# A change to a kernel

A Trainium2 kernel in Tile. Each change is traced through the code before it is run; then its result is given, and at the end why.

## The inputs

From the reference program:

~~~python
D_MODEL = 1024
BATCH = 1
SEQ = 512
DEPTH = 2
N_MIXERS = 3
POOL_WINDOWS = (2, 4, 8, 16)
POOL_GROUPS = len(POOL_WINDOWS)
POOL_GROUP_DIM = D_MODEL // POOL_GROUPS
SGU_CHUNK = 128
SGU_WIDTH = D_MODEL
SGU_HEAD_DIM = 128
SGU_HEADS = SGU_WIDTH // SGU_HEAD_DIM
MLA_HEADS = 16
MLA_Q_LORA = 256
MLA_KV_LORA = 128
MLA_NOPE = 128
MLA_ROPE = 64
MLA_V = 128
ROPE_THETA = 10000.0
Q_BLOCK = 128
D_FF = 4 * D_MODEL
RMS_EPS = 1e-6
LN_EPS = 1e-5
MAX_POS_OFFSET = 4096
N_POOL_LAYERS = len(range(0, DEPTH, N_MIXERS))
N_SGU_LAYERS = len(range(1, DEPTH, N_MIXERS))
N_MLA_LAYERS = len(range(2, DEPTH, N_MIXERS))
kernel_name = 'hybrid_pool_sgu_mla_decoder'
~~~

The reference program's inputs, by name, type and shape:

~~~text
x: float32 [1, 512, 1024]
c: float32 [1, 1024]
positions: int32 [1, 512]
ada_w: float32 [2, 1024, 6144]
ada_b: float32 [2, 6144]
norm_mix_g: float32 [2, 1024]
norm_mlp_g: float32 [2, 1024]
pool_w: float32 [1, 4, 256, 256]
pool_scale: float32 [1, 1024]
sgu_w_in: float32 [1, 1024, 2048]
sgu_ln_g: float32 [1, 1024]
sgu_ln_b: float32 [1, 1024]
sgu_w_s: float32 [1, 8, 128, 128]
sgu_b_s: float32 [1, 8, 128]
sgu_w_out: float32 [1, 1024, 1024]
mla_w_dq_dkv: float32 [0, 1024, 448]
mla_q_norm_g: float32 [0, 256]
mla_kv_norm_g: float32 [0, 128]
mla_w_uq: float32 [0, 256, 3072]
mla_w_ukv: float32 [0, 128, 4096]
mla_w_o: float32 [0, 2048, 1024]
mlp_w1: float32 [2, 1024, 4096]
mlp_w2: float32 [2, 4096, 1024]
final_g: float32 [1024]
~~~

## The kernel

This version passes the check below. Parts that the changes do not touch are left out, as marked.

~~~python
from contextlib import ExitStack
import concourse.bass as bass
import concourse.tile as tile
from concourse import mybir
from concourse._compat import with_exitstack
F32 = mybir.dt.float32
F32R = mybir.dt.float32r
AF = mybir.ActivationFunctionType
ALU = mybir.AluOpType
PSUM = bass.MemoryType.PSUM
PE = mybir.EngineType.PE
P = 128
D = 1024
S = 512
KD = D // P
NT = S // P
HEADS = 8
RMS_EPS = 1e-6
LN_EPS = 1e-5
SWEEP = 7
LATE = 5
PAD = 8
UNDER = 16
RESET = 48
LEAD = 4
EX = 12
EXW, EXE, EXP, LAG, AHEAD = 3, 1.8, 61, 3, 5
LINE = 128
V_C, V_ADAB, V_MIX, V_MLP, V_N = 0, 8, 104, 120, 136
def c_sc(n, k):
    return 24 * n + 2 * k
def c_sh(n, k):
    return 24 * n + 2 * k + 1
def c_g(n, k):
    return 24 * n + 16 + k
LOADS = """
    x m20 ag2 m22 m21 m23 gt11 pw2 gt10 m12 m10 m13 m11 m33 ag0 m01 pw1 m02 m00 m03 m32 m30 ag3 pw0 m31
    n11 pw3 raw0 n00 n21 n01 raw1
"""
WORK = """
# ... lines 41 to 46 left out
GM = [0, 2, 3]
GT = [1]
BUSY = {"rowc": 10, "gm2": 7, "win2": 3, "gm3": 2, "rb": 2, "sweep": 4}
EARLY = 2
@with_exitstack
def decoder_kernel(ctx: ExitStack, tc: tile.TileContext, xtok, vecs, rows, fgrow, ada0, adag, ada1, pool_w, w1s, w1f, w1b, w2, w_v, w_u, w_o, wsT, lnp, bs, out):
    nc = tc.nc
    V, A, G, T = nc.vector, nc.scalar, nc.gpsimd, nc.tensor
    ctx.enter_context(tc.manual_schedule(engines={PE}))
    big = ctx.enter_context(tc.tile_pool(name="big", bufs=1))
    w4 = ctx.enter_context(tc.tile_pool(name="w4", bufs=3))
    wts = ctx.enter_context(tc.tile_pool(name="wts", bufs=5))
    cp = ctx.enter_context(tc.tile_pool(name="cp", bufs=1))
    sm = ctx.enter_context(tc.tile_pool(name="sm", bufs=3))
    ps = ctx.enter_context(tc.tile_pool(name="ps", bufs=4, space=PSUM))
    xz = ctx.enter_context(tc.tile_pool(name="xz", bufs=4, space=PSUM))
    ALL = slice(None)
    tok = [slice(P * t, P * t + P) for t in range(NT)]
    def shift(pool, words):
        if words % LINE:
            pool.tile([P, words % LINE], F32, name="shift", tag=f"shift{len(shifts)}", bufs=1)
            shifts.append(words)
    shifts = []
    def f32(t):
        return t.bitcast(F32)
    def bank(name, pool=None):
        pool = pool or ps
        return pool.tile([P, S], F32, name=name, tag="mm" if pool is ps else "xz")
    vec = cp.tile([P, V_N], F32, name="vec")
    nc.sync.dma_start(vec, vecs)
    ones = cp.tile([P, P], F32, name="ones")
    V.memset(ones, 1.0)
    mhalf = cp.tile([P, 4], F32, name="mhalf")
    G.memset(mhalf, -0.5)
    ident = cp.tile([P, P], F32, name="ident")
    G.memset(ident, 0.0)
    G.affine_select(out=ident, in_=ident, compare_op=ALU.not_equal, fill=1.0, base=0, pattern=[[-1, P]], channel_multiplier=1)
    mods = [cp.tile([P, 48], F32, name=f"mods{i}") for i in range(2)]
    scl = [[cp.tile([P, KD], F32, name=f"scl{i}{n}") for n in range(2)] for i in range(2)]
    late = []
    def slot(tag, shape, name, dt=F32):
        pool = big if tag in ("P0", "P1", "P2", "P3", "R0", "R1", "R2", "S6", "S7") else late[0]
        return pool.tile(shape, dt, name=name, tag=tag)
    def hparts(tags):
        return [slot(t, [P, 2, 2, S], "hb", F32R) for t in tags]
# ... lines 92 to 95 left out
    cb = big.tile([P, D], F32, name="cb", tag="cb")
    gbs = [big.tile([P, D], F32, name="gb", tag="gb")]
    def X(t):
        return x_[t // 2][:, t % 2]
    def H(k, c):
        return h_[k // 2][:, 0, k % 2, c], h_[k // 2][:, 1, k % 2, c]
    def H2(k, c):
        return h_[k // 2][:, 0, :, c], h_[k // 2][:, 1, :, c]
    shift(sm, 64)
    def mod(i, c):
        return mods[i][:, c : c + 1]
    def raw4(src, name="raw"):
        r = w4.tile([P, D], F32, name=name, tag="w4")
        nc.sync.dma_start(r, src)
        return r
    def wtile(tag, dt=F32R):
        return wts.tile([P, D + 64], dt, name=tag, tag=tag)
    def wpair(at=0):
        return tuple(wtile(tag)[:, at : at + D] for tag in ("wh", "wl"))
    def split(r, n=1, at=0):
        h, l = wpair(at)
        for q in range(n):
            c = slice(D // n * q, D // n * (q + 1))
            A.activation(h[:, c], r[:, c], AF.Copy)
            V.tensor_tensor(l[:, c], r[:, c], f32(h[:, c]), ALU.subtract)
        return h, l
    def cut(hl_, *ix):
        return hl_[0][ix], hl_[1][ix]
    def mm3(o, w, m, first, last, two={}, **kw):
        (wh, wl), (mh, ml) = w, m
        for q, (a, b) in enumerate(((wl, mh), (wh, ml), (wh, mh))):
            at = two.get(q)
            for c in (slice(0, at), slice(at, None)) if at else (ALL,):
                T.matmul(o[:, c], a, b[:, c], start=first and q == 0 and not c.start, stop=last and q == 2 and c.stop is None, **kw)
    def finish_mods(i, b, pm):
        V.tensor_tensor(mods[i][:, 2 * b : 2 * b + 2], pm, vec[:, V_ADAB + 48 * i + 2 * b : V_ADAB + 48 * i + 2 * b + 2], ALU.add)
        n, q = divmod(b, 12)
        if q < 8:
            g0 = (V_MIX, V_MLP)[n] + 8 * i + q
            V.scalar_tensor_tensor(scl[i][n][:, q : q + 1], mod(i, 2 * b), 1.0, vec[:, g0 : g0 + 1], ALU.add, ALU.mult)
    pmv = {}
    def ada_tile(i, t, src, get):
        r = get()
        nc.sync.dma_start(r, src)
        ada_column(i, t, r)
    def ada_column(i, t, r, keep=lambda ins: ins):
        b, j = divmod(t, 2)
        if j == 0:
            pmv[i, b] = sm.tile([P, 2], F32, name="pmv", tag="pmv")
        keep(V.scalar_tensor_tensor(r, r, 1.0, cb, ALU.mult, ALU.mult, accum_out=pmv[i, b][:, j : j + 1]))
        if j == 1:
            finish_mods(i, b, pmv.pop((i, b)))
    def get4():
        return w4.tile([P, D], F32, name="ada", tag="w4")
    def ada_pair(i, b, src, tag):
        r = slot(tag, [P, 2, D], "ada")
        nc.sync.dma_start(r, src.rearrange("q p c -> p q c"))
        pm = sm.tile([P, 2], F32, name="pmv", tag="pmv")
        for j in range(2):
            V.scalar_tensor_tensor(r[:, j], r[:, j], 1.0, cb, ALU.mult, ALU.mult, accum_out=pm[:, j : j + 1])
        finish_mods(i, b, pm)
    dram = ctx.enter_context(tc.tile_pool(name="dram", bufs=1, space=bass.MemoryType.DRAM))
    def spread_cols(cols, name):
        po = bank("pb")[0:KD, 0:P]
        T.transpose(po, cols, ident)
        r = sm.tile([KD, P], F32, name="line", tag="line", bufs=1)
        A.activation(r, po, AF.Copy)
        line = dram.tile([KD, P], F32, name=name)
        G.dma_start(line, r)
        gbs[:] = [big.tile([P, D], F32, name="gb", tag="gb")]
        G.dma_start(gbs[0], line.rearrange("(o k) p -> o (k p)", o=1).to_broadcast([P, D]))
    xd = {}
    def spill(h):
        xd[h] = dram.tile([P, 2, D], F32, name=f"xd{h}")
        G.dma_start(xd[h], x_[h])
    def reload(h, tag):
        x_[h] = slot(tag, [P, 2, D], f"x{h}")
        nc.sync.dma_start(x_[h], xd[h])
    def power(v, n):
        r = sm.tile([P, n], F32, name="rr", tag=f"rr{n}")
        G.tensor_tensor(r, v, mhalf[:, 0:n], ALU.pow)
        return r
    def rsqrt(src, mul, eps, n):
        v = sm.tile([P, n], F32, name="rv", tag=f"rv{n}")
        V.tensor_scalar(v, src, mul, eps, ALU.mult, ALU.add)
        return power(v, n)
    with (
        tc.tile_pool(name="st", bufs=1) as st,
        tc.tile_pool(name="st2", bufs=2) as st2,
        tc.manual_schedule(engines={mybir.EngineType.DVE, mybir.EngineType.Activation, mybir.EngineType.SP}),
    ):
        row = st.tile([P, D], F32, name="row")
        for r in range(3):
            (nc.sync, nc.scalar)[r > 0].dma_start(row[32 * r : 32 * r + 1], rows[r : r + 1])
        W = P + 16
        band = st.tile([P, 2, 4, W], F32, name="band")
# ... lines 192 to 198 left out
        edge = st.tile([P, 16], F32, name="edge")
        for t in range(16):
            V.memset(edge[:, t : t + 1], 1.0 / (t + 1))
        def edges():
            for g in range(4):
                win = 2 << g
                m = band[:, 0, g, : win - 1]
                V.scalar_tensor_tensor(m, edge[:, : win - 1], float(win), m, ALU.mult, ALU.mult)
            m = band.rearrange("p n g w -> p (n g) w")[:, :, 0:P]
            V.tensor_tensor(m, m, ident.unsqueeze(1).to_broadcast([P, 8, P]), ALU.subtract)
        ss = cp.tile([P, NT], F32, name="ss")
        sqs = {e: st.tile([P, D], F32, name=f"sq{j}") for j, e in enumerate((V, A))}
        def squares(out, t, c, on):
            j = sqs[on][:, 0 : c.stop - c.start]
            if on is A:
                A.activation(j, X(t)[:, c], AF.Square, scale=D**-0.5, accum_out=out)
            else:
                V.scalar_tensor_tensor(j, X(t)[:, c], 1.0 / D, X(t)[:, c], ALU.mult, ALU.mult, accum_out=out)
        ca = st.tile([P, KD], F32, name="ca")
        A.activation(ca, vec[:, V_C : V_C + KD], AF.Silu)
        cab = st.tile([P, KD, P], F32, name="cab")
        psb = st.tile([P, D], F32, name="psb")
        def busy(name, o, what=None):
            what = cab.rearrange("p k c -> p (k c)") if what is None else what
            n = min(256, what.shape[-1])
            for _ in range(BUSY.get(name, 0)):
                T.matmul(o[:, 0:n], ones, what[:, 0:n], start=True, stop=True)
        def spread_row(o, r, f):
            for n in range(2):
                pc = bank("pc")
                if (r, n) == (0, 0):
                    busy("rowc", pc, ones)
                T.matmul(pc, ones[32 * r : 32 * r + 1, :], row[32 * r : 32 * r + 1, S * n : S * n + S], start=True, stop=True)
                A.activation(o[:, S * n : S * n + S], pc, f)
        bandr = st.tile([P, NT, 4, W], F32, name="bandr")
        rt = []
        def rms():
            v0 = sm.tile([P, NT], F32, name="rv4", tag="rv4")
            V.tensor_scalar(v0, ss, RMS_EPS, None, ALU.add)
            rt.append(power(v0, NT))
        def bands():
            for t in range(NT):
                A.activation(bandr[:, t], band[:, 1 if t else 0], AF.Copy, scale=rt[0][:, t : t + 1])
        slots = [(w4, "w4")] * 3 + [(wts, "wh"), (wts, "wl")] * 5
        tiles, taken, nslot = {}, {tag: [] for tag in ("w4", "wh", "wl")}, [0]
        queue = LOADS.split()
        pw = st.tile([P, KD, 256], F32, name="pw")
        def places(name):
            kind = name.rstrip("0123456789")
            if kind == "n" and int(name[1]) > 1:
                return slots[0:1]
            return [slots[(nslot[0] + j) % len(slots)] for j in range({"ag": 2, "m": 1, "gt": 1, "n": 1}.get(kind, 0))]
        def load(name):
            kind, d = name.rstrip("0123456789"), [int(c) for c in name if c.isdigit()]
            for j, (pool, tag) in enumerate(places(name)):
                r = pool.tile([P, D], F32, name="ada", tag=tag) if pool is w4 else wtile(tag, F32)[:, 0:D]
# ... lines 255 to 267 left out
        def loads():
            def free(pool, tag):
                bufs = 3 if pool is w4 else 5
                return len(taken[tag]) < bufs or taken[tag][-bufs]
            while queue and all(free(*at) for at in places(queue[0])):
                load(queue.pop(0))
        def take(name, j=0):
            r, tag, n = tiles.pop((name, j))
            taken[tag][n] = True
            return r
        def column(name, out):
            r = take(name)
            V.scalar_tensor_tensor(r, r, 1.0, cb, ALU.mult, ALU.mult, accum_out=out)
        b0 = st.tile([P, KD], F32, name="b0")
        pm4 = [sm.tile([P, 4], F32, name="pm4", tag=f"pm4{g}", bufs=1) for g in range(4)]
        pmg = [sm.tile([P, 2], F32, name="pmg", tag=f"pmg{g}", bufs=1) for g in range(4)]
        def m(g, j):
            column(f"m{g}{j}", pm4[g][:, j : j + 1])
        def fin(g):
            win = 2 << g
            c, k = slice(4 * g, 4 * g + 4), slice(2 * g, 2 * g + 2)
            V.tensor_tensor(mods[0][:, c], pm4[g], vec[:, V_ADAB + c.start : V_ADAB + c.stop], ALU.add)
            V.scalar_tensor_tensor(scl[0][0][:, k], mods[0][:, c.start : c.stop : 2], 1.0, vec[:, V_MIX + k.start : V_MIX + k.stop], ALU.add, ALU.mult)
            sh = mods[0][:, c.start + 1 : c.stop : 2]
            V.scalar_tensor_tensor(b0[:, k], sh, win * (1.0 / win), sh, ALU.mult, ALU.subtract)
        pgs, dgs = {}, {}
        def gm(g):
            po = pgs[g] = bank("pg", xz)[:, 0:256]
            busy(f"gm{g}", po)
            for j in range(2):
                r = take(f"ag{g}", j).rearrange("p (k c) -> p k c", k=4)
                for k in range(4):
                    T.matmul(po, cab[:, 4 * j + k], r[:, k], start=(j + k == 0), stop=False)
            T.matmul(po, ones[32:33, :], row[32:33, 256 * g : 256 * g + 256], start=False, stop=True)
        def gt(g, j):
            column(f"gt{g}{j}", pmg[g][:, j : j + 1])
        def gc(g):
            pm = pmg[g]
            dg = dgs[g] = st2.tile([P, 2, P], F32, name="dgg", tag="dgg")
            V.tensor_tensor(pm, pm, vec[:, V_ADAB + c_g(0, 2 * g) : V_ADAB + c_g(0, 2 * g) + 2], ALU.add)
            for j in range(2):
                A.activation(dg[:, j], ident, AF.Copy, scale=pm[:, j : j + 1])
        def bc(g):
            pgs[g] = bank("pg", xz)[:, 0:256]
            T.matmul(pgs[g], ones, dgs.pop(g), start=True, stop=True)
        def we(g):
            gp = st2.tile([P, 256], F32, name="gp", tag="gp")
            V.tensor_tensor(gp, pgs.pop(g), psb[:, 256 * g : 256 * g + 256], ALU.mult)
            c = slice(2 * g, 2 * g + 2)
            V.tensor_tensor(pw[:, c], pw[:, c], gp.unsqueeze(1).to_broadcast([P, 2, 256]), ALU.mult)
        pqs, pds, pos = {}, {}, {}
        def windows(g):
            for k in (2 * g, 2 * g + 1):
                po = pqs[k] = bank("pq")
                if k % 2 == 0:
                    busy(f"win{g}", po)
                for t in range(NT):
                    n = P if t == NT - 1 else W
                    T.matmul(po[:, P * t : P * t + n], X(t)[:, P * k : P * k + P], bandr[:, t, g, 0:n], start=(t == 0), stop=(t == NT - 1), skip_group_check=True)
        def pooled(g):
            for k in (2 * g, 2 * g + 1):
                pds[k] = st2.tile([P, S], F32, name="pd", tag=f"pd{k % 2}")
                A.activation(pds[k], pqs.pop(k), AF.Identity, bias=b0[:, k : k + 1], scale=scl[0][0][:, k : k + 1])
        def product(g):
            for h in range(2):
                po = pos[g, h] = bank("po", xz).rearrange("p (t c) -> p t c", t=2)
                for q in range(2):
                    t = 2 * h + q
                    for j in range(2):
                        T.matmul(po[:, q], pds[2 * g + j][:, P * t : P * t + P], pw[:, 2 * g + j], start=(j == 0), stop=(j == 1))
        def xf(k):
            return h32[k // 4][:, k % 4]
        ssg = st.tile([P, NT, 4], F32, name="ssg")
        def add(g, h):
            c = slice(256 * g, 256 * g + 256)
            V.tensor_tensor(x_[h][:, :, c], x_[h][:, :, c], pos.pop((g, h)), ALU.add)
        def sums_of(g, t, on=A):
            squares(ssg[:, t, g : g + 1], t, slice(256 * g, 256 * g + 256), on)
        pxs = {}
        def turn(g):
            for k in (2 * g, 2 * g + 1):
                pxs[k] = bank("px")
            for h in range(2):
                for k in (2 * g, 2 * g + 1):
                    for t in (2 * h, 2 * h + 1):
                        T.transpose(pxs[k][:, P * t : P * t + P], X(t)[:, P * k : P * k + P], ident)
        def turned(g):
            for k in (2 * g, 2 * g + 1):
                A.activation(xf(k), pxs.pop(k), AF.Copy)
        wk = {}
        pm2 = {}
        def n_(k, j):
            if k not in pm2:
                pm2[k] = sm.tile([P, 2], F32, name="pm2", tag="pmv")
            column(f"n{k}{j}", pm2[k][:, j : j + 1])
        def n_fin(k):
            for q in range(2):
                c, b = c_sc(1, k) + q, V_ADAB + c_sc(1, k) + q
                A.activation(mod(0, c), pm2[k][:, q : q + 1], AF.Identity, bias=vec[:, b : b + 1])
            g = vec[:, V_MLP + k : V_MLP + k + 1]
            A.activation(scl[0][1][:, k : k + 1], mod(0, c_sc(1, k)), AF.Identity, scale=g, bias=g)
        def sweep_load(k):
            r = st2.tile([P, D], F32, name="raw", tag="raw")
            nc.sync.dma_start(r[:, 0 : P * SWEEP], w1s[k])
            wk[k] = [r[:, 0 : P * SWEEP]]
        def sweep_hi(k):
            wk[k] += [t[:, 0 : P * SWEEP] for t in wpair()]
            A.activation(wk[k][1], wk[k][0], AF.Copy)
        def sweep_lo(k):
            V.tensor_tensor(wk[k][2], wk[k][0], f32(wk[k][1]), ALU.subtract)
        s3 = sm.tile([P, NT], F32, name="s3", tag="s3", bufs=1)
        diag = st.tile([P, NT, P], F32, name="diag")
        rbs = []
        def sum3():
            V.tensor_reduce(s3, ssg[:, :, 0:3], mybir.AxisListType.X, ALU.add)
            V.tensor_scalar(s3, s3, RMS_EPS, None, ALU.add)
        def tot():
            V.tensor_tensor(s3, s3, ssg[:, :, 3], ALU.add)
            rt.append(power(s3, NT))
        def spread_norms():
            rbs.append(bank("rb", xz))
            busy("rb", rbs[0])
            for t in range(NT):
                r = rt[1][:, t : t + 1]
                if t % 2:
                    V.tensor_scalar(diag[:, t], ident, r, None, ALU.mult)
                else:
                    A.activation(diag[:, t], ident, AF.Copy, scale=r)
                T.matmul(rbs[0][:, tok[t]], ones, diag[:, t], start=True, stop=True)
        def norm_hi(k):
            t = xf(k)
            V.scalar_tensor_tensor(t, t, scl[0][1][:, k : k + 1], rbs[0], ALU.mult, ALU.mult)
            A.activation(H(k, ALL)[0], t, AF.Identity, bias=mod(0, c_sh(1, k)))
        def norm_lo(k):
            h, l = H(k, ALL)
            V.scalar_tensor_tensor(l, xf(k), mod(0, c_sh(1, k)), f32(h), ALU.add, ALU.subtract)
        def norm_out(k):
            A.activation(xf(k), xf(k), AF.Identity, bias=mod(0, c_sh(1, k)))
        work = dict(
            rowc=lambda: spread_row(cb, 0, AF.Silu),
            rowp=lambda: spread_row(psb, 2, AF.Copy),
            cab=lambda: V.tensor_copy(cab, ca.unsqueeze(2).to_broadcast([P, KD, P])),
            sq=lambda t, on=A: squares(ss[:, t : t + 1], t, slice(0, D), on),
            sm=sums_of, rms=rms, edge=edges, bandr=bands, m=m, n=n_, nf=n_fin, fin=fin, gm=gm, gt=gt, gc=gc, bc=bc, we=we,
            win=windows, pd=pooled, pr=product, ad=add, tn=turn, td=turned, s=lambda _: sum3(), tot=tot,
            diag=spread_norms, hi=sweep_hi, lo=sweep_lo,
        )
        loads()
        for op in WORK.split():
# ... lines 417 to 419 left out
            loads()
        sweep = [bank("po", xz) for _ in range(SWEEP - 4)] + [bank("po") for _ in range(4)]
        busy("sweep", sweep[0])
        for k in range(KD):
            norm_hi(k)
            if k + 1 < KD:
                queue += [n for n in (f"n{k + 1}0", f"raw{k + 1}", f"n{k + 1}1") if n not in LOADS]
                loads()
                if f"n{k + 1}0" not in WORK:
                    n_(k + 1, 0)
                norm_lo(k)
                sweep_hi(k + 1)
                if f"n{k + 1}1" not in WORK:
                    n_(k + 1, 1)
                n_fin(k + 1)
# ... lines 435 to 438 left out
            if k == KD - 2:
                spill(0)
                spill(1)
            (xh, xl), (wh, wl) = H(k, ALL), wk[k][1:]
            fs = [slice(P * f, P * f + P) for f in range(SWEEP)]
            for f in range(EARLY):
# ... lines 445 to 450 left out
    late.append(ctx.enter_context(tc.tile_pool(name="late", bufs=1)))
    shift(late[0], PAD)
    ORDER = (1, 5, 6, 3, 2, 7)
    IN_X = (1, 6, 7, 4)
    CHAIN = {5: (0, 1), 6: (1, 1), 4: (1, 0)}
    TAKES = {1: (0, 0), 2: (0, 0), 6: (0, 1), 3: (0, 1), 5: (1, 1), 7: (1, 1), 4: (1, 0)}
    first, half = slice(0, 256), slice(256, 512)
    def minus(o, p, q):
        V.tensor_tensor(o, p, q, ALU.subtract)
    def parts(o, a):
        A.activation(o[0], a, AF.Copy)
        V.tensor_tensor(o[1], a, f32(o[0]), ALU.subtract)
    class Sums:
        def __init__(self):
            self.of = {1: lambda k: H(k, first), 2: lambda k: H(4 + k, first), 4: lambda k: H(4 + k, half), 7: lambda k: H(k, half)}
        def step(self, n):
            def a(r, j):
                return h32[j][:, :, 256 * r : 256 * r + 256]
            def operand(m, tag):
                t = slot(tag, [P, 2, 4, 256], "as", F32R)
                self.of[m] = lambda k: (t[:, 0, k], t[:, 1, k])
                return t[:, 0], t[:, 1]
            if n == 0:
                minus(a(1, 0), a(1, 0), a(1, 1))
                parts(operand(5, "R2"), a(1, 0))
            elif n == 1:
                minus(a(1, 0), a(1, 0), a(0, 0))
                parts(operand(6, "R0"), a(1, 0))
            elif n == 2:
                V.tensor_tensor(a(0, 1), a(0, 1), a(1, 0), ALU.add)
                V.scalar_tensor_tensor(a(1, 0), a(1, 0), -1.0, a(1, 1), ALU.mult, ALU.subtract)
# ... lines 482 to 485 left out
    def mlp(i, extra, units, final):
        GS = ["S0", "S1", "S4", "S5", "S2", "S3", "S6", "S7"] if i == 0 else ["S4", "S5", "S6", "S7", "P2", "P0", "P3", "P1"]
        YS = ["P0", "P1"] if i == 0 else ["S0", "S1"]
        XT = ["P2", "P3"] if i == 0 else ["S2", "S3"]
        TS = ["T0", "T2", "R2", "T1"]
        gs, ys, asums = {}, {}, Sums()
        def G_(c, r, j):
            at = c // 2, r, j
            if at not in gs:
                gs[at] = slot(GS[4 * at[0] + 2 * r + j], [P, 2, 4, 256], "g")
            return gs[at][:, c % 2]
        def y(t, dh):
            if t // 2 not in ys:
                ys[t // 2] = slot(YS[t // 2], [P, 2, D], "y")
            return ys[t // 2][:, t % 2, S * dh : S * dh + S]
        def square(t):
            A.activation(t, t, AF.Square)
        def put(f, po):
            c, q = divmod(f, 8)
            j, p = divmod(q, 4)
            with tc.high_priority():
                for r in range(2):
                    A.activation(G_(c, r, j)[:, p], po[:, 256 * r : 256 * r + 256], AF.Relu)
        def squares(f):
            c, q = divmod(f, 8)
            j, p = divmod(q, 4)
            for r in range(2):
                square(G_(c, r, j)[:, p])
        def f_prep(u):
            return split(raw4(w1f[u - SWEEP]))
        def f_run(u, w):
            po = bank("po")
            wv = w[0].rearrange("p (k c) -> p k c", k=KD), w[1].rearrange("p (k c) -> p k c", k=KD)
            for k in range(KD):
                mm3(po, cut(wv, ALL, k), H(k, ALL), k == 0, k == KD - 1)
            put(u, po)
            squares(u)
        blks = {}
        def chain(c):
            for q in range(2):
                t = blks[c, q, 0, 0] = slot(f"T{c % 2}{q}", [P, D], f"ch{c}{q}q")
                nc.sync.dma_start(t, w1b[i, 2 * c + q, 0, 0])
        spare = []
        def in_gb(c, j, r, n):
            return ((r, n) == (1, 0) and (i, c, j) != (1, 0, 0)) or (i, r, n, j) == (1, 1, 1, 1) and c < 2
        def blk(c, j, r, n):
            if (c, j, r, n) not in blks:
                if in_gb(c, j, r, n):
                    assert spare.pop(0) == (c, j, r, n)
                    t = blks[c, j, r, n] = gbs.pop() if gbs and i == 0 else big.tile([P, D], F32, name=f"raw{c}{j}{r}{n}q", tag="gb")
                    nc.sync.dma_start(t, w1b[i, 2 * c + j, r, n])
                else:
                    blks[c, j, r, n] = raw4(w1b[i, 2 * c + j, r, n], f"raw{c}{j}{r}{n}q")
            return blks[c, j, r, n]
        more = {}
        ss_ = [u for k, u in units if k == "s"]
        def s_prep(u):
            c, j, m = u
            def b(r, n):
                return blk(c, j, r, n)
            def add(o, r, n):
                G.dma_start(o, w1b[i, 2 * c + j, r, n], accum_op=ALU.add)
            t = b(0, 0)
            if m in (5, 6):
                V.tensor_tensor(t, t, b(*CHAIN[m]), ALU.add)
            if m == 5:
                add(b(0, 1), 1, 1)
            wb = b(1, 1) if m == 3 else b(1, 0) if m == 2 else b(0, 1) if m == 7 else t
            w = split(wb, 1, RESET if m == 1 else UNDER)
            if m == 6:
                add(t, *CHAIN[4])
            for at in more.get(u, ()):
                blk(*at)
            if spare and (u == ss_[0] or in_gb(c, j, *{2: (1, 0), 3: (1, 1)}.get(m, (0, 0)))):
                blk(*spare[0])
            return w
        XS, ZS = {}, {}
        def s_run(u, w):
            c, j, m = u
            banks = XS if m in IN_X else ZS
            start, stop = m in (1, 5, 2), m in (4, 3, 2)
            if start:
                banks[c, j] = bank(f"b{c}{j}{m}q", xz if m in IN_X else ps)
            po = banks[c, j].rearrange("p (a t) -> p a t", a=2)
            wv = w[0].rearrange("p (k c) -> p k c", k=4), w[1].rearrange("p (k c) -> p k c", k=4)
            for f in range(2):
                for k in range(4):
                    mm3(po[:, f], cut(wv, ALL, k, slice(P * f, P * f + P)), asums.of[m](k), start and f + k == 0, stop and f + k == 4, skip_group_check=True)
            r, n = TAKES[m]
            t = G_(c, r, j)[:, 2 * n : 2 * n + 2]
            with tc.high_priority():
                if m in (1, 6, 5):
                    A.activation(t, po, AF.Copy)
                elif m == 2:
                    V.tensor_tensor(t, t, po, ALU.add)
                elif m == 3:
                    V.tensor_tensor(t, po, t, ALU.subtract)
                elif m == 7:
                    V.tensor_tensor(t, t, po, ALU.subtract)
                else:
                    A.activation(t, po, AF.Relu)
            if m in (2, 3, 7):
                A.activation(t, t, AF.Relu)
            if m in (2, 3, 7, 4):
                square(t)
        ts, b2 = {}, {}
        def t_load(c):
            if c == 2:
                t = slot("R2", [P, 2, D], "bt")
                ts[c] = [t[:, q] for q in range(2)]
            else:
                ts[c] = [slot(f"{TS[c]}{q}", [P, D], "bt") for q in range(2)]
            for q in range(2):
                nc.sync.dma_start(ts[c][q], piece(c, 0, 0, q))
        def piece(c, r, n, q):
            return w2[i, c, r, n][:, 2 * q : 2 * q + 2].rearrange("p a b -> p (a b)")
        def b_load(c):
            t = slot(XT[c % 2], [P, 2, D], "b")
            b2[c] = [t[:, q] for q in range(2)]
            for q in range(2):
                nc.sync.dma_start(b2[c][q], piece(c, 1, 1, q))
        turn = []
        def p_prep(u):
            c, m = u
            def q(r, j):
                return G_(c, r, j)
            a = {1: q(0, 0), 5: q(1, 0), 6: q(1, 0), 3: q(0, 0), 7: q(1, 0), 2: q(0, 1), 4: q(1, 1)}[m]
            if m == 5:
                minus(a, a, q(1, 1))
            elif m == 6:
                minus(a, a, q(0, 0))
            elif m == 3:
                V.tensor_tensor(a, q(0, 1), q(1, 0), ALU.add)
            elif m == 7:
                V.scalar_tensor_tensor(a, a, -1.0, q(1, 1), ALU.mult, ALU.subtract)
            turn.append(u)
            o = slot(f"R{len(turn) % 2}", [P, 2, 4, 2, P], "o", F32R)
            parts((o[:, 0].rearrange("p a h t -> p a (h t)"), o[:, 1].rearrange("p a h t -> p a (h t)")), a)
            if m == 1 and c not in ts:
                t_load(c)
            if m == 3 and c not in b2:
                b_load(c)
            nxt = {1: CHAIN[5], 5: CHAIN[6], 6: CHAIN[4], 3: (0, 1)}.get(m)
            w = []
            for q in range(2):
                r = raw4(piece(c, 1, 0, q)) if m == 2 else (b2 if m in (3, 7) else ts)[c][q]
                w.append(split(r))
                if nxt:
                    G.dma_start(r, piece(c, *nxt, q), accum_op=ALU.add)
            if m == 7 and c + 2 < 4:
                b_load(c + 2)
            return (o[:, 0], o[:, 1]), w
        XB, ZB, WB = {}, {}, {}
        def p_run(u, ready):
            c, m = u
            o, w = ready
            banks = XB if m in IN_X else WB if m == 2 else ZB
            start, stop = c == 0 and m in (1, 5, 2), c == 3 and m in (4, 3, 2)
            if start:
                for hf in range(2):
                    banks[hf] = bank("pm", ps if m == 2 else xz)
            end = m == 4 and c == 3
            if not end:
                for q in range(2):
                    for n, (a, b) in enumerate(((0, 0), (1, 0), (0, 1))):
                        for p in range(2):
                            for hf in range(2):
                                T.matmul(banks[hf], o[a][:, 2 * q + p, hf], w[q][b][:, S * p : S * p + S], start=start and q + n + p == 0, stop=stop and q + n + p == 4, skip_group_check=True)
            for n in range(8) if end else ():
                p, hf = n % 4, n // 4
                wv = cut(w[p // 2], ALL, slice(S * (p % 2), S * (p % 2) + S))
                if i and hf:
                    continue
                mm3(banks[hf], cut(o, ALL, p, hf), wv, False, p == 3, skip_group_check=True)
                if p == 3 and hf == 0:
                    final(2, 0, 0, S, banks[0], None)
            if end:
                if i == 0:
                    final(3, 0, 0, S, banks[1], None)
                else:
                    for n in range(2):
                        cs = slice(256 * n, 256 * n + 256)
                        for p in range(4):
                            wv = cut(w[p // 2], ALL, slice(S * (p % 2) + cs.start, S * (p % 2) + cs.stop))
                            mm3(banks[1][:, cs], cut(o, ALL, p, 1), wv, False, p == 3, skip_group_check=True)
                        final(3, 0, cs.start, 256, banks[1][:, cs], None)
                return
            if c < 3:
                return
            r, dh = TAKES[m]
            for hf in range(2):
                t = 2 * r + hf
                yt = y(t, dh)
                if m in (1, 5, 6):
                    with tc.high_priority():
                        A.activation(yt, banks[hf], AF.Copy, scale=-1.0 if m == 6 else 1.0)
                else:
                    with tc.high_priority():
                        V.tensor_tensor(yt, yt, banks[hf], ALU.subtract if m == 7 else ALU.add)
        def sum_up(t, dh):
            final(t, dh, 0, S, y(t, dh), None)
        run_ = {"f": f_run, "s": s_run, "p": p_run}
        prep = {"f": f_prep, "s": s_prep, "p": p_prep}
        calls = dict(sum=sum_up, tl=t_load, bl=b_load, cl=chain, a=asums.step, put=put, sq=squares, xl=lambda h: reload(h, XT[h]))
        items = {"f": 1, "s": 1, "p": 2}
        need = {}
        for n, (c, j, m) in enumerate(ss_):
            for at in {2: [(c, j, 1, 0)], 5: [(c, j, 0, 1)], 6: [(c, j, 1, 1)]}.get(m, []):
                need.setdefault(at, n)
        spare[:] = [at for at in need if in_gb(*at)]
        for at, n in need.items():
            if not in_gb(*at):
                more.setdefault(ss_[max(n - LEAD, 0)], []).append(at)
        real = [n for n, (k, u) in enumerate(units) if k in prep]
        ready = {}
        for n, (kind, u) in enumerate(units):
            if kind in calls:
                calls[kind](*u)
                continue
            if kind == "x":
                u()
                continue
            x = real.index(n)
            s = 0
            for m in real[x:]:
                s += items[units[m][0]]
                if s > AHEAD and m != n:
                    break
                if m not in ready:
                    ready[m] = prep[units[m][0]](units[m][1])
            for f in extra.get(x, ()):
# ... lines 717 to 719 left out
    def gated(t, c0, n, src, y=None):
        tmp = sm.tile([P, S], F32, name="tmp", tag="tmp", bufs=2)[:, 0:n]
        xt = X(t)[:, c0 : c0 + n]
        if y is not None:
            V.tensor_tensor(y, y, src, ALU.add)
        V.tensor_tensor(tmp, src if y is None else y, gbs[0][:, c0 : c0 + n], ALU.mult)
        V.tensor_tensor(xt, xt, tmp, ALU.add)
        pair, cs = sums.setdefault(t // 2, (sm.tile([P, 2, 4], F32, name="sums", tag=f"sums{t // 2}", bufs=1), ([], [])) if t // 2 not in sums else None)
        s, cs = pair[:, t % 2], cs[t % 2]
        cs.append(c0)
        o = s[:, len(cs) - 1 : len(cs)]
        if len(cs) == 3:
# ... lines 732 to 734 left out
    def total(t):
        s = sums[t // 2][0][:, t % 2]
        V.tensor_scalar(s[:, 3:4], s[:, 0:1], s[:, 1:2], RMS_EPS, ALU.add, ALU.add)
        return s
    def roots(hf, one=False):
        pair = sums.pop(hf)[0]
        v = sm.tile([P, 2], F32, name="rv", tag="rv2")
        if one:
            r = sm.tile([P, 2], F32, name="rr", tag="rr2")
# ... lines 744 to 747 left out
        with tc.high_priority():
            V.scalar_tensor_tensor(v, pair[:, :, 0], RMS_EPS, pair[:, :, 1], ALU.add, ALU.add)
            r, r1 = power(v, 2), sm.tile([P, 2], F32, name="r1", tag="r1")
            tc.keep_in_program_order(V.tensor_copy(r1, r))
        return r1
    def normed(hf, i, n, rr=None):
        xs = []
        rr = roots(hf, n == 1) if rr is None else rr()
        x2 = slot(f"R{hf}", [P, 2, D], "xs") if n else None
        for r in range(2):
            t = x2[:, r] if n else w4.tile([P, D], F32, name="xs", tag="w4")
            A.activation(t, X(2 * hf + r), AF.Copy, scale=rr[:, r : r + 1])
            xs.append(t)
        c = slice(256 * hf, 256 * hf + 256)
        if (i, n, hf) == (1, 0, 0):
            h_[:] = hparts(["S0", "S1", "S2", "S3"])
        if (i, n, hf) == (1, 1, 0):
            h32[:] = [slot(f"P{j}", [P, 4, S], "h32") for j in range(2)]
            h_[:] = hparts(["S0", "S1", "S2", "S3"])
        for k in range(0, KD, 2):
            px = bank("px")
            for q in range(2):
                for r in range(2):
                    T.transpose(px[:, 256 * q + P * r : 256 * q + P * r + P], xs[r][:, P * (k + q) : P * (k + q) + P], ident)
            tt = h32[k // 4][:, k % 4 : k % 4 + 2, c] if i and n else sm.tile([P, 2, 256], F32, name="tt", tag="tmp", bufs=2)
            for q in range(2):
                a, b = scl[i][n][:, k + q : k + q + 1], mod(i, c_sh(n, k + q))
                if q or n:
                    A.activation(tt[:, q], px[:, 256 * q : 256 * q + 256], AF.Identity, bias=b, scale=a)
                else:
                    V.tensor_scalar(tt[:, q], px[:, 0:256], a, b, ALU.mult, ALU.add)
            if (i, n, hf) != (1, 1, 1):
                parts(H2(k, c), tt)
    def s_units(c, j, ms=ORDER):
        return [("s", (c, j, m)) for m in ms]
    def rest(*at):
        us = s_units(*at, ORDER[1:])
        for g in range(2 * at[0] + at[1] + 1, 8):
            at, last = divmod(g, 2), at
            us += s_units(*at, (1,)) + s_units(*last, (4,)) + s_units(*at, ORDER[1:] if g < 7 else (5, 6, 3, 7, 2))
        return us + s_units(*at, (4,))
    def p_units(*sums):
        us = [("p", (c, m)) for m in (1, 5, 6) for c in range(4)]
        us += [("p", u) for u in ((0, 3), (1, 3), (1, 2), (0, 7), (1, 7), (2, 3), (3, 3), (2, 2), (2, 7), (3, 7), (3, 2))]
        us.insert(4, ("p", (0, 2)))
        after(us, ("p", (1, 6)), ("bl", (0,)), ("bl", (1,)))
        us += [("p", (c, 4)) for c in range(4)]
        after(us, ("p", (2, 2)), ("xl", (0,)))
        after(us, ("p", (2, 7)), ("xl", (1,)))
        after(us, ("p", (3, 7)), ("sum", (0, 1)), ("sum", (1, 1)))
        for at, t, dh in sums:
            after(us, ("p", at), ("sum", (t, dh)))
        return us
    def after(us, at, *what):
        n = us.index(at) + 1
        us[n:n] = what
    def spread(i, name):
        return lambda: spread_cols(mods[i][:, c_g(1, 0) : c_g(1, 0) + KD], name)
    def columns(cols, when):
        extra = {}
        for n, (i, t, src, tag) in enumerate(cols):
            r = []
            def fetch(src=src, tag=tag, r=r):
                r.append(slot(tag, [P, D], "ada") if tag else get4())
                tc.keep_in_program_order(nc.sync.dma_start(r[0], src))
            def column(i=i, t=t, r=r):
                ada_column(i, t, r[0], tc.keep_in_program_order)
            extra.setdefault(int(when(n)), []).append(fetch)
            extra.setdefault(int(when(n)) + (LAG if tag else 2), []).insert(0, column)
        return extra
    cols = [(0, 40 + q, ada1[q]) for q in range(8)] + [(1, q, ada1[8 + q]) for q in range(16)]
    cols = [(*c, f"T2{n % 2}" if n < 8 + EX else None) for n, c in enumerate(cols)]
    ex = columns(cols, lambda n: EXW + EXE * n if n < 8 + EX else EXP + n - 8 - EX)
    us = [("cl", (1,)), ("cl", (2,))] + [("put", (f, sweep[f])) for f in (3, 0, 1, 2, 4, 5, 6)] + [("f", 7), ("a", (0,))]
    us += s_units(1, 0, (1, 2)) + [("a", (1,)), ("sq", (0,)), ("sq", (1,))] + s_units(1, 1, (1, 2)) + [("a", (2,)), ("sq", (2,)), ("sq", (3,))] + s_units(1, 0, (5, 6)) + [("a", (3,)), ("sq", (4,)), ("sq", (5,)), ("sq", (6,))]
    us += s_units(1, 0, (3, 7)) + s_units(1, 1, (5,)) + s_units(1, 0, (4,)) + s_units(1, 1, (6, 3, 7)) + s_units(2, 0, (1,)) + s_units(1, 1, (4,)) + [("cl", (3,))]
    us += rest(2, 0)
    after(us, ("s", (3, 1, 3)), ("tl", (0,)))
    us += p_units(((3, 2), 0, 0), ((3, 2), 1, 0), ((1, 4), 2, 1), ((1, 4), 3, 1))
    rr = []
    after(us, ("p", (1, 4)), ("x", lambda: normed(0, 1, 0, rr.pop)))
    after(us, ("p", (0, 4)), ("x", lambda: rr.append(roots(0))))
    after(us, ("p", (1, 5)), ("x", spread(0, "gain0")))
    mlp(0, ex, us, lambda t, dh, c0, n, src, y: gated(t, S * dh + c0, n, src, y))
    def blocks(src):
        w = [split(raw4(src[q].rearrange("p a b -> p (a b)"))) for q in range(4)]
        return lambda k: cut(w[k // 2], ALL, slice(S * (k % 2), S * (k % 2) + S))
    v2 = [slot(f"P{r}", [P, 2, D], "v") for r in range(2)]
    vt = [v2[t // 2][:, t % 2].rearrange("p (a b) -> p a b", a=2) for t in range(NT)]
# ... lines 837 to 845 left out
    for ch in range(2):
        wv = blocks(w_v[ch])
        for hf in range(2):
            ts = (2 * hf, 2 * hf + 1)
            pos = {t: bank("po", xz) for t in ts}
            for k in range(KD):
                for t in ts:
                    mm3(pos[t], H(k, tok[t]), wv(k), k == 0, k == KD - 1)
                if k == LATE and (ch, hf) == (0, 0):
                    with tc.high_priority():
                        normed(1, 1, 0)
            for t in ts:
                A.activation(vt[t][:, ch], pos[t], AF.Gelu)
    for t in range(NT):
        v = vt[t]
        stt = sm.tile([P, 2, V.BN_STATS_DIM], F32, name="stt", tag="stt")
        for ch in range(2):
            V.bn_stats(stt[:, ch, :], v[:, ch])
        ag = sm.tile([P, V.BN_AGGR_DIM], F32, name="ag", tag="ag")
# ... lines 865 to 871 left out
    ur, gt2 = {}, {}
    ex = [lambda: spread_cols(mods[1][:, c_g(0, 0) : c_g(0, 0) + KD], "gainm")]
    ex += [lambda q=q: ada_tile(1, q, ada1[8 + q], get4) for q in range(24, 40)]
    ex[0:0] = [lambda q=q: ada_tile(1, q, ada1[8 + q], get4) for q in range(16, 24)]
    def do_u(n):
        for q in range(n, min(n + 3, KD)):
            if q not in wu:
                if q % 2 == 0:
                    ur[q // 2] = slot(("R1", "R2")[q // 2 % 2], [P, 2, D], "ur")
                    nc.sync.dma_start(ur[q // 2], w_u[q : q + 2].rearrange("q p c -> p q c"))
                wu[q] = split(ur[q // 2][:, q % 2])
        po = bank("po")
        wv = wu[n][0].rearrange("p (k c) -> p k c", k=KD), wu[n][1].rearrange("p (k c) -> p k c", k=KD)
        for k in range(KD):
            mm3(po, cut(wv, ALL, k), H(k, ALL), k == 0, k == KD - 1)
        u[n] = u4[n // 2][:, n % 2] if n < 4 else u4[2][:, n - 4]
        A.activation(u[n], po, AF.Gelu)
# ... lines 889 to 891 left out
    def do_mix(hd):
        po = bank("po", xz)
        ch, c0 = hd // 4, P * (hd % 4)
        for t in range(NT):
            T.matmul(po[:, tok[t]], vt[t][:, ch, c0 : c0 + P], wb[0][:, hd], start=True, stop=True)
        p4 = po.rearrange("p (a b) -> p a b", a=4)
        V.tensor_tensor(p4, p4, wb[1][:, hd, :].unsqueeze(1).to_broadcast([P, 4, P]), ALU.add)
# ... lines 899 to 901 left out
        h, l = gt2[hd // 2][:, hd % 2, 0], gt2[hd // 2][:, hd % 2, 1]
        A.activation(h, u[hd], AF.Copy)
        V.tensor_tensor(l, u[hd], f32(h), ALU.subtract)
        gt[hd] = h, l
    for op in "u0 u1 u2 u3 m0 u4 m1 m2 u5 m3 m4 u6 m5 u7 m6 m7".split():
        (do_u if op[0] == "u" else do_mix)(int(op[1]))
    for dh in range(2):
        wo = blocks(w_o[dh])
        early = 6 if dh == 0 else KD
        pos = {}
        for t, ks in ((0, range(early)), (1, range(early)), (0, range(early, KD)), (1, range(early, KD)), (2, range(KD)), (3, range(KD))):
            if t not in pos:
                pos[t] = bank("po", xz)
            for k in ks:
                mm3(pos[t], cut(gt[k], ALL, tok[t]), wo(k), k == 0, k == KD - 1)
            if KD - 1 in ks:
                gated(t, S * dh, S, pos[t])
                if ex:
                    ex.pop(0)()
                if dh == 1 and t == 2:
                    normed(0, 1, 1)
                    spill(0)
    fgb = []
    def load_fg():
        fgb.append(big.tile([P, D], F32, name="fgb", tag="cb"))
        nc.sync.dma_start(fgb[0], fgrow.rearrange("(o a) -> o a", o=1).to_broadcast([P, D]))
    def out_rows(t):
        r = power(total(t)[:, 3:4], 1)
        for j in range(2):
            c = slice(S * j, S * j + S)
            V.scalar_tensor_tensor(X(t)[:, c], X(t)[:, c], r, fgb[0][:, c], ALU.mult, ALU.mult)
            nc.sync.dma_start(out[t, :, j], X(t)[:, c])
    done, r2 = [], []
    def last1(t, dh, c0, n, src, y):
        if t < 2 or dh:
            gated(t, S * dh + c0, n, src, y)
            done.append(t)
            if done.count(t) == 2:
                out_rows(t)
            elif t == 3:
                V.tensor_tensor(X(t)[:, S:D], X(t)[:, S:D], fgb[0][:, S:D], ALU.mult)
            return
        with tc.manual_schedule(engines={mybir.EngineType.DVE, mybir.EngineType.Activation, mybir.EngineType.SP}):
            gated(t, S * dh + c0, n, src, y)
            done.append(t)
            if done.count(3) < 2:
                return
            xa, xt = X(2), X(3)
            if done.count(3) == 2:
                r2.append(power(total(2)[:, 3:4], 1))
                V.tensor_tensor(xa[:, 0:S], xa[:, 0:S], fgb[0][:, 0:S], ALU.mult)
                A.activation(xa[:, 0:S], xa[:, 0:S], AF.Copy, scale=r2[0])
                nc.sync.dma_start(out[2, :, 0], xa[:, 0:S])
                total(3)
# ... lines 956 to 960 left out
            nc.sync.dma_start(out[2, :, 1], xa[:, S:D])
            A.activation(xt[:, S:D], xt[:, S:D], AF.Copy, scale=r)
            nc.scalar.dma_start(out[3, :, 1], xt[:, S:D])
            for c in (slice(256, S), slice(0, 256)):
                V.scalar_tensor_tensor(xt[:, c], xt[:, c], r, fgb[0][:, c], ALU.mult, ALU.mult)
            nc.sync.dma_start(out[3, :, 0], xt[:, 0:S])
    ex = columns([(1, 40 + q, ada1[48 + q], f"T2{q % 2}") for q in range(8)], lambda n: 20 + 2 * n)
    def h_late():
        for k in (4, 6):
            parts(H2(k, slice(256, 512)), h32[1][:, k - 4 : k - 2, 256:512])
    def second():
        with tc.high_priority():
            normed(1, 1, 1)
        spill(1)
    us = [("cl", (0,)), ("cl", (1,))] + s_units(0, 0, (1, 2)) + s_units(0, 1, (1,)) + [("x", second), ("a", (0,))] + s_units(0, 1, (2,)) + [("a", (1,)), ("x", h_late)] + s_units(1, 0, (1, 2)) + [("a", (2,))] + s_units(1, 1, (1, 2)) + [("a", (3,))]
    for m in (5, 6, 3, 7):
        us += [("s", (0, j, m)) for j in range(2)]
    us += [("s", (1, 0, 5)), ("s", (0, 0, 4)), ("s", (1, 1, 5)), ("s", (0, 1, 4)), ("cl", (2,))]
    for m in (6, 3, 7):
        us += [("s", (1, j, m)) for j in range(2)]
    us += [("s", (2, 0, 1)), ("s", (1, 0, 4))] + rest(2, 0)
    after(us, ("s", (2, 0, 5)), ("s", (1, 1, 4)), ("cl", (3,)))
    after(us, ("s", (2, 1, 4)), ("x", load_fg))
    after(us, ("s", (3, 1, 3)), ("tl", (0,)))
    us += p_units(((0, 4), 0, 0), ((0, 4), 1, 0), ((1, 4), 2, 1), ((2, 4), 3, 1))
    after(us, ("p", (1, 5)), ("x", spread(1, "gain1")))
    mlp(1, ex, us, last1)
def _ada_columns():
    tiles = []
    for n in range(2):
        sh, sc, g = (8 * (3 * n + m) for m in range(3))
        for k in range(KD):
            tiles += [sc + k, sh + k]
        tiles += [g + k for k in range(KD)]
    return tiles
def _lay_out(inp):
    import numpy as np
    def f(name):
        return np.asarray(inp[name], dtype=np.float32)
    def cols(v):
        return v.reshape(-1, P).T
    def fmajor(w, ct):
        return w.reshape(KD, P, -1, ct).transpose(2, 1, 0, 3).reshape(-1, P, KD * ct)
    def halves(w):
        return w.reshape(4, 2, P, 2, S).transpose(3, 0, 2, 1, 4)
# ... lines 1006 to 1032 left out
def kernel(**inputs):
# ... lines 1034 to 1037 left out
    for name, a in _lay_out(inputs).items():
        arrays[f"in_{name}"] = a
        args.append(nc.dram_tensor(f"in_{name}", a.shape, mybir.dt.from_np(a.dtype), kind="ExternalInput").ap())
    args.append(nc.dram_tensor("out_0", (4, P, 2, S), F32, kind="ExternalOutput").ap())
    with tile.TileContext(nc) as tc:
        decoder_kernel(tc, *args)
    r = _run(nc, [arrays], core_ids=[0])
# ... lines 1045 to 1047 left out
~~~

## The check

Each version is built for the chip and then run in the instruction-level simulator with its race detector on. The run must end, and the outputs must be finite and agree with the reference within bounds. A version can fail by a data race, a semaphore race, a deadlock, NaN or inf, wrong values, a read of memory that it has not written, or a refusal by the build. The simulator fills memory that was never written with NaN and refuses most reads of bytes that still belong to an earlier tile. Tile gives a tile its slot at its first write; tiles of one tag take their slots in the order in which the code first writes them, while other ready work may be reordered; a deadlock over slots is found when the kernel is built.

## Change 1, to the kernel above

~~~diff
--- before.py
+++ after.py
@@ -22,6 +22,7 @@
 PAD = 8
 UNDER = 16
 RESET = 48
+PLAIN = [(0, 1, 0), (0, 1, 1), (1, 0, 0)]
 LEAD = 4
 EX = 12
 EXW, EXE, EXP, LAG, AHEAD = 3, 1.8, 61, 3, 5
@@ -71,7 +72,19 @@
         return t.bitcast(F32)
     def bank(name, pool=None):
         pool = pool or ps
-        return pool.tile([P, S], F32, name=name, tag="mm" if pool is ps else "xz")
+        t = pool.tile([P, S], F32, name=name, tag="mm" if pool is ps else "xz")
+        if pool is ps:
+            given.append(t)
+        return t
+    given = []
+    def seeded(full, name, w):
+        for t in reversed(given[-2:]):
+            if any(t is u for u in full):
+                full[:] = [u for u in full if u is not t]
+                return t
+        t = bank(name)
+        T.matmul(t, w[:, 0:P], w[:, 0:S], start=True, stop=True, skip_group_check=True)
+        return t
     vec = cp.tile([P, V_N], F32, name="vec")
     nc.sync.dma_start(vec, vecs)
     ones = cp.tile([P, P], F32, name="ones")
@@ -559,11 +572,11 @@
             if spare and (u == ss_[0] or in_gb(c, j, *{2: (1, 0), 3: (1, 1)}.get(m, (0, 0)))):
                 blk(*spare[0])
             return w
-        XS, ZS = {}, {}
+        XS, ZS, WS, full = {}, {}, {}, []
         def s_run(u, w):
             c, j, m = u
-            banks = XS if m in IN_X else ZS
-            start, stop = m in (1, 5, 2), m in (4, 3, 2)
+            banks = XS if m in IN_X else WS if m == 2 else ZS
+            start, stop = m in (1, 5) or m == 2 and (i, c, j) in PLAIN, m in (4, 3, 2)
             if start:
                 banks[c, j] = bank(f"b{c}{j}{m}q", xz if m in IN_X else ps)
             po = banks[c, j].rearrange("p (a t) -> p a t", a=2)
@@ -574,9 +587,12 @@
             r, n = TAKES[m]
             t = G_(c, r, j)[:, 2 * n : 2 * n + 2]
             with tc.high_priority():
-                if m in (1, 6, 5):
+                if m == 1 and (i, c, j) not in PLAIN:
+                    WS[c, j] = seeded(full, f"b{c}{j}2q", w[0])
+                    A.activation(WS[c, j], XS[c, j], AF.Copy)
+                elif m in (1, 6, 5):
                     A.activation(t, po, AF.Copy)
-                elif m == 2:
+                elif m == 2 and (i, c, j) in PLAIN:
                     V.tensor_tensor(t, t, po, ALU.add)
                 elif m == 3:
                     V.tensor_tensor(t, po, t, ALU.subtract)
@@ -584,8 +600,10 @@
                     V.tensor_tensor(t, t, po, ALU.subtract)
                 else:
                     A.activation(t, po, AF.Relu)
-            if m in (2, 3, 7):
+            if m in (3, 7) or m == 2 and (i, c, j) in PLAIN:
                 A.activation(t, t, AF.Relu)
+            if m in (2, 3):
+                full.append(banks[c, j])
             if m in (2, 3, 7, 4):
                 square(t)
         ts, b2 = {}, {}
@@ -640,10 +658,10 @@
             c, m = u
             o, w = ready
             banks = XB if m in IN_X else WB if m == 2 else ZB
-            start, stop = c == 0 and m in (1, 5, 2), c == 3 and m in (4, 3, 2)
+            start, stop = c == 0 and m in (1, 5), c == 3 and m in (4, 3, 2)
             if start:
                 for hf in range(2):
-                    banks[hf] = bank("pm", ps if m == 2 else xz)
+                    banks[hf] = bank("pm", xz)
             end = m == 4 and c == 3
             if not end:
                 for q in range(2):
@@ -673,17 +691,25 @@
             if c < 3:
                 return
             r, dh = TAKES[m]
+            if m == 1:
+                WB.update((hf, seeded(full, "pm", w[0][0])) for hf in range(2))
             for hf in range(2):
                 t = 2 * r + hf
+                if m == 1:
+                    with tc.high_priority():
+                        A.activation(WB[hf], banks[hf], AF.Copy)
+                    continue
+                if m == 2:
+                    continue
                 yt = y(t, dh)
-                if m in (1, 5, 6):
+                if m in (5, 6):
                     with tc.high_priority():
                         A.activation(yt, banks[hf], AF.Copy, scale=-1.0 if m == 6 else 1.0)
                 else:
                     with tc.high_priority():
                         V.tensor_tensor(yt, yt, banks[hf], ALU.subtract if m == 7 else ALU.add)
         def sum_up(t, dh):
-            final(t, dh, 0, S, y(t, dh), None)
+            final(t, dh, 0, S, y(t, dh) if dh else WB[t], None)
         run_ = {"f": f_run, "s": s_run, "p": p_run}
         prep = {"f": f_prep, "s": s_prep, "p": p_prep}
         calls = dict(sum=sum_up, tl=t_load, bl=b_load, cl=chain, a=asums.step, put=put, sq=squares, xl=lambda h: reload(h, XT[h]))
@@ -789,7 +815,7 @@
     def p_units(*sums):
         us = [("p", (c, m)) for m in (1, 5, 6) for c in range(4)]
         us += [("p", u) for u in ((0, 3), (1, 3), (1, 2), (0, 7), (1, 7), (2, 3), (3, 3), (2, 2), (2, 7), (3, 7), (3, 2))]
-        us.insert(4, ("p", (0, 2)))
+        us.insert(5, ("p", (0, 2)))
         after(us, ("p", (1, 6)), ("bl", (0,)), ("bl", (1,)))
         us += [("p", (c, 4)) for c in range(4)]
         after(us, ("p", (2, 2)), ("xl", (0,)))
@@ -972,7 +998,7 @@
         with tc.high_priority():
             normed(1, 1, 1)
         spill(1)
-    us = [("cl", (0,)), ("cl", (1,))] + s_units(0, 0, (1, 2)) + s_units(0, 1, (1,)) + [("x", second), ("a", (0,))] + s_units(0, 1, (2,)) + [("a", (1,)), ("x", h_late)] + s_units(1, 0, (1, 2)) + [("a", (2,))] + s_units(1, 1, (1, 2)) + [("a", (3,))]
+    us = [("cl", (0,)), ("cl", (1,))] + s_units(0, 0, (1,)) + s_units(0, 1, (1,)) + s_units(0, 0, (2,)) + [("x", second), ("a", (0,))] + s_units(0, 1, (2,)) + [("a", (1,)), ("x", h_late)] + s_units(1, 0, (1,)) + s_units(1, 1, (1,)) + s_units(1, 0, (2,)) + [("a", (2,))] + s_units(1, 1, (2,)) + [("a", (3,))]
     for m in (5, 6, 3, 7):
         us += [("s", (0, j, m)) for j in range(2)]
     us += [("s", (1, 0, 5)), ("s", (0, 0, 4)), ("s", (1, 1, 5)), ("s", (0, 1, 4)), ("cl", (2,))]
~~~

### Trace

1. The hunks in order.
   - `PLAIN` is a constant of three (i, c, j) triples.
   - `bank` now logs every `ps` tile (tag "mm", 4 slots) in `given`. `seeded` returns a recent tile found in `full`, or a new bank opened by one dummy matmul.
   - `s_run` gets `WS` and `full`. m = 2 uses `WS`, and `start` for m = 2 holds only for PLAIN triples.
   - The m = 1 evacuation of a non-PLAIN triple copies `XS` into `WS` rather than into `t`.
   - m = 2 of a non-PLAIN triple falls to `A.activation(t, po, AF.Relu)`. `full` collects finished m = 2 and m = 3 banks.
   - `p_run` starts only m = 1 and 5, always in `xz`. `WB` is seeded at (3, 1). m = 2 no longer writes `y`, and `sum_up` reads `WB[t]` for dh = 0.
   - (0, 2) moves one place later in `p_units`.
   - The MLP 1 list is reordered: (0,0,1), (0,1,1), (0,0,2), `second`, (0,1,2); likewise for c = 1.

2. Is the seed added or overwritten? The fresh path issues `T.matmul(t, w[:, 0:P], w[:, 0:S], start=True, ...)`. That is 128 stationary columns, 512 moving columns and a whole [128, 512] bank. The Trainium skill's PSUM page says a first matmul clears the bank's bits and any matmul write sets them for its columns, while ScalarE writes leave the bits alone. So all 512 columns are set, the ACT copy replaces the data, and the m = 2 matmuls with `start` false add onto it.

3. Are reused banks fully set? A bank enters `full` after m = 3 or m = 2. Both follow loops over f = 0, 1, each writing 256 columns, so all 512 bits are set. m = 5 opened the Z bank with `start` at f + k = 0 only. The copy into the reused bank follows the subtract or relu that read it, through tile dependencies. This closes.

4. Does each m = 2 find its `WS[c, j]`? For PLAIN (0,1,0), (0,1,1), (1,0,0), `start` makes the bank, and `t` was filled by the m = 1 copy. Every other triple passes m = 1 first, in `rest` and in both literal lists. The sum relu(M1 + M2) is the same, and m = 6, 3 and 7 use other (r, n) parts of G. Values agree.

5. `p_run` operands: `w[0][0]` is the high half of the first split, [P, D] F32R, legal as both matmul operands. The seed is made at (3, 1), unit index 3. (0, 2) is inserted at index 5, after (0, 5), so `WB` exists first. `WB` keys hf = 0, 1 equal t = 0, 1, as TAKES[1] and TAKES[2] are (0, 0).

6. Does anything read an unwritten `y`? Sums with dh = 0 name only t = 0 and 1, and these now take `WB`. Sums with dh = 1 read `y(t, 1)`, written first by m = 5 (t = 2, 3) and m = 6 (t = 0, 1). Dh = 0 for t = 2, 3 goes from the end unit to `final`. In `gated`, a PSUM `src` with `y` None gives one PSUM input and one SBUF input `gbs[0]`. This is legal.

7. How long are "mm" banks held? In `rest`, W for g is normally the Z of g−1, being the last given tile that is in `full`, and one new Z follows. Two are live at most. In `p_units`, the two `WB` banks span one `pb` allocation from `spread`. The later `px` banks of `normed(0, 1, 0)` in MLP 0 come after (1, 4), while sums (0,0) and (1,0) follow (3, 2). No trouble there.

8. The start of MLP 1 has another bank user. PE is under `manual_schedule`, so its order is the code's.
   - (0,0,1): PLAIN, no `ps` bank.
   - (0,1,1): not PLAIN. `full` is a new empty list, so `seeded` makes a new tile W01, first written by the dummy matmul.
   - (0,0,2): PLAIN, new tile W00.
   - `second`: `normed(1, 1, 1)` loops `for k in range(0, KD, 2)`, giving px0, px1, px2, px3.
   - (0,1,2): the matmuls into W01, then the relu, W01's last read at the earliest.

   W01 is therefore held across five further first writes in a tag with four slots.

9. Does that block? First writes in order: W01, W00, px0, px1, px2, px3. With slots taken in turn, px2, the fifth, falls on W01's slot and waits for its release. The release needs the relu of (0,1,2), which needs PE matmuls placed after px2's transposes. PE would wait at px2 for work behind it on its own queue: a cycle, found at build.

10. Does another slot rescue it? If any free slot may be taken, W00 is released after its VectorE add, px0 and px1 after their reads, and nothing there depends on (0,1,2); then px2 proceeds. So this turns on whether slots rotate. The kernel's own bookkeeping for its pools, `len(taken[tag]) < bufs or taken[tag][-bufs]`, waits for the tile exactly `bufs` places earlier. `given[-2:]` also limits reuse by position in the allocation order. Both fit rotation, but neither proves it. The earlier list had no bank held over `second`: (0,1,2) opened its bank afterwards.

11. The c = 1 group: W10, W11, then (1,0,2) and (1,1,2) with no `px` between. Two banks are held and nothing wraps. Only (0,1) spans `second`. Had (0,1) been the plain one, W00 would end before the `px` banks. The order (0,0,1), (0,1,1), (0,0,2) gives (0,0) the gap that only a seeded bank needs.

12. Remaining places. The ACT copy reads an `xz` bank and writes a `ps` bank, two different banks. First writes of G tiles shift from m = 1 to m = 6, but each G part has its own tag. The cross-engine orders are tile dependencies. The elided parts of `gated` carry nothing that the verdict needs.

13. Weighing: accumulation, operands, values and reads hold. The one serious fault is W01 held across the four `px` banks in a four-slot tag, with its release behind them on PE. That makes a slot cycle at build if slots are handed out in rotation, which the kernel's own bookkeeping points to. If any free slot serves, the version would run correctly. The forecast is a deadlock, with real doubt on the slot rule.

Verdict before the run: it deadlocks (chance of passing: 40 in 100).

### Result

The version passed the check. It also gave the right result on a Trainium2 chip.

## Why change 1 passed

A near version read memory that it had not written, or went out of bounds:

~~~text
RuntimeError: Attempt to read data for sbuf tensor hb_4677 (id: 637) accessed memory that's potentially conflicting with
  - hb_3489 (line 101, id: 461)
~~~

From that version to this one (the hunks that bear on the fault; 6 others are left out):

~~~diff
--- before.py
+++ after.py
@@ -77,5 +78,5 @@
         return t
     given = []
-    def seeded(full, name):
+    def seeded(full, name, w):
         for t in reversed(given[-2:]):
             if any(t is u for u in full):
@@ -83,5 +84,5 @@
                 return t
         t = bank(name)
-        T.matmul(t, *(lambda h, l: (h[:, 0:P], h))(*H(0, ALL)), start=True, stop=True, skip_group_check=True)
+        T.matmul(t, w[:, 0:P], w[:, 0:S], start=True, stop=True, skip_group_check=True)
         return t
     vec = cp.tile([P, V_N], F32, name="vec")
@@ -587,9 +588,11 @@
             t = G_(c, r, j)[:, 2 * n : 2 * n + 2]
             with tc.high_priority():
-                if m == 1:
-                    WS[c, j] = seeded(full, f"b{c}{j}2q")
+                if m == 1 and (i, c, j) not in PLAIN:
+                    WS[c, j] = seeded(full, f"b{c}{j}2q", w[0])
                     A.activation(WS[c, j], XS[c, j], AF.Copy)
-                elif m in (6, 5):
+                elif m in (1, 6, 5):
                     A.activation(t, po, AF.Copy)
+                elif m == 2 and (i, c, j) in PLAIN:
+                    V.tensor_tensor(t, t, po, ALU.add)
                 elif m == 3:
                     V.tensor_tensor(t, po, t, ALU.subtract)
~~~

The delicate place is the dummy matmul that opens a fresh bank in `seeded`. Its product is discarded, since `A.activation(WS[c, j], XS[c, j], AF.Copy)` overwrites the data, but its operands must still be written bytes. Here they are `w[:, 0:P]` and `w[:, 0:S]`, with `w[0]` passed by `s_run` and `w[0][0]` by `p_run`: the high half that `split` fills over all D columns and that the unit's own matmuls have just read.

The near version used `H(0, ALL)`, all 512 columns. In MLP 1 the `hb` tiles on S0 to S3 are new: `(i, n, hf) == (1, 1, 0)` makes them, and by then only columns 0 to 255 are written. Columns 256 to 511 come later: `second`, which calls `normed(1, 1, 1)`, follows (0,0,1) and (0,1,1), and even that call fills only `h32`, since `if (i, n, hf) != (1, 1, 1)` skips its `parts`. `h_late`, after `second`, writes that half of `h_` for k = 4 to 7, and no printed line writes it for k = 0 before the dummy matmul. The message names one `hb` tile read over an earlier `hb`; likely the (1, 0, 0) set under the same tag. `PLAIN` alone would not cure it, since MLP 1's (0,1,1) stays seeded before `second`.

The accumulation also holds. The Trainium skill's PSUM page says a matmul write sets the bits and ScalarE writes leave them alone, so m = 2 adds to the copied value. The deciding rule, that the simulator refuses most reads of bytes that still belong to an earlier tile, this matmul's operand among them, comes from the check's text and the message.

The trace in hindsight. Step 9 went wrong: "With slots taken in turn, px2, the fifth, falls on W01's slot". Rotation was assumed. Tile allocates from a pool of free slots, so with W01 holding one of four, the other three serve W00 and the `px` banks, whose releases do not need (0,1,2). Step 10 saw this escape, then leaned on `taken[tag][-bufs]`, which is only the kernel's own prefetch throttle for "w4", "wh" and "wl", and on `given[-2:]`, a reuse window. Neither is the allocator's rule.

Step 2 quoted `T.matmul(t, w[:, 0:P], w[:, 0:S], ...)` but checked only shape and bits, never who wrote `w`. `split`, called in `s_prep` and `p_prep`, answers that in print.

Step 12's "First writes of G tiles shift from m = 1 to m = 6" is too wide: in MLP 1 the (0,1) tile is first written by m = 2. The feared deadlock is not in this version: it built and ran.

To carry over. When a dummy matmul is added only to open a PSUM bank, check that every operand column is already written at each of its calls, especially where an operand tile is filled in halves. Before calling a slot deadlock, check whether another slot of the tag can come free without the blocked work.
